# Transformer trunk: gated-convolution mixer, causal decay attention, two feed-forward blocks

A Trainium2 kernel in Tile, and a series of changes to it. Each change is traced through the code, then its result is given.

The kernel runs a gated-convolution mixer, a gated feed-forward block with a convolution, causal attention with a decay, and a second feed-forward block over 512 tokens of width 1024. The fp32 operands of the large projections are split into a high and a low part, and three TensorE products per pair accumulate in PSUM; the mixer and feed-forward output projections use a seven-product block scheme in `Seven`, two PSUM banks per unit. A `Line` lists weight units in order: `use` loads and starts units ahead within a cap, and generators in `pending` write the remaining pieces into the 12 "w" buffers when `mid` runs. In the mixer and feed-forward stages `in_order` pins ScalarE, VectorE and GpSimd each to code order, while matmuls and the DMAs issued from `nc.sync` are ordered by data, bank and slot dependencies. The residual passes between blocks through the DRAM tile `xsp`.

## The inputs

The reference program's inputs, by name, type and shape:

~~~text
x: float32 [1, 512, 1024]
attn_norm: float32 [2, 1024]
ffn_norm: float32 [2, 1024]
a_w_in: float32 [1, 1024, 3072]
a_conv: float32 [1, 3, 1024]
a_w_out: float32 [1, 1024, 1024]
kv_norm: float32 [1024]
w_kvf: float32 [1024, 2064]
b_f: float32 [16]
k_norm: float32 [64]
b_w_qg: float32 [1, 1024, 2048]
q_norm: float32 [1, 64]
b_w_out: float32 [1, 1024, 1024]
ffn_w_up: float32 [2, 1024, 5632]
ffn_conv: float32 [2, 3, 2816]
ffn_w_down: float32 [2, 2816, 1024]
~~~

## The kernel

This version passes the check below.

~~~python
from contextlib import ExitStack, contextmanager
import concourse.bass as bass
import concourse.tile as tile
from concourse import mybir
from concourse._compat import with_exitstack
F32 = mybir.dt.float32
F32R = mybir.dt.float32r
BF16 = mybir.dt.bfloat16
AF = mybir.ActivationFunctionType
ALU = mybir.AluOpType
PSUM = bass.MemoryType.PSUM
DRAM = bass.MemoryType.DRAM
P = 128
T = 512
D = 1024
KT = D // P
HT = T // 2
H = 16
NP = H // 2
HD = 64
DFF = 2816
JT = DFF // P
NB = T // P
EPS = 1e-6
PG = {"mix": 0, "ffn0": 8, "kv": 16, "attn": 24, "ffn1": 32}
PC_A = 40
PC_F = (64, 64 + 66)
PC_QN = 196
PC_KN = 197
PC_BF = 198
NPAR = 208
C_ID = 0
C_MASK = 128
C_E = 256
C_ET = 384
NCST = 384 + 1024
@with_exitstack
def trunk(ctx: ExitStack, tc: tile.TileContext, x_t, a_in, a_out, up0, down0, wk, wv, wf, wqg, b_out,
          up1, down1, par, cst, out_t):
    nc = tc.nc
    const = ctx.enter_context(tc.tile_pool(name="const", bufs=1))
    misc = ctx.enter_context(tc.tile_pool(name="misc", bufs=8))
    small = ctx.enter_context(tc.tile_pool(name="small", bufs=3))
    normed_ = ctx.enter_context(tc.tile_pool(name="norm", bufs=16))
    banks = {n: ctx.enter_context(tc.tile_pool(name=n, bufs=b, space=PSUM))
             for n, b in (("mm", 2), ("st", 4), ("at", 2))}
    dram = ctx.enter_context(tc.tile_pool(name="dram", bufs=1, space=DRAM))
    pool = {}
    def stage(*sizes):
        pools = ExitStack()
        pool.clear()
        for name, bufs in sizes:
            pool[name] = pools.enter_context(tc.tile_pool(name=name, bufs=bufs))
        return pools
    count = [0]
    def new(pool, tag, shape, dtype, **kw):
        count[0] += 1
        return pool.tile(shape, dtype, tag=tag, name=f"{tag}_{count[0]}", **kw)
    def G(dtype=F32):
        return new(pool["g"], "g", [P, T], dtype)
    def M(dtype=F32):
        return new(misc, "m", [P, T], dtype)
    def N():
        return new(normed_, "n", [P, T], F32R)
    def W(dtype=F32):
        return new(pool["w"], "w", [P, 2 * T], dtype)
    def R():
        return new(pool["raw"], "raw", [P, 2 * T], F32)
    def S():
        return new(pool["sum"], "sum", [P, 2 * T], F32)
    turn = [0]
    def bank(name):
        return new(banks[name], name, [P, T], F32)
    def mmps():
        turn[0] += 1
        return bank(("mm", "mm", "st", "st", "st", "st")[turn[0] % 6])
    pr = const.tile([P, NPAR], F32, tag="pr", name="pr")
    cs = const.tile([P, C_ET], F32, tag="cs", name="cs")
    dense = (("raw", 4), ("sum", 4), ("g", 32), ("w", 12))
    pools = stage(*dense)
    x = [G() for _ in range(KT)]
    ones = const.tile([P, P], F32R, tag="ones", name="ones")
    nc.vector.memset(ones.bitcast(F32), 1.0)
    busy = G(F32R)
    nc.vector.memset(busy.bitcast(F32), 0.0)
    idle = bank("at")
    one1 = const.tile([P, 16], F32, tag="one1", name="one1")
    nc.vector.memset(one1, 1.0)
    ident = cs[:, C_ID:C_ID + P]
    def parts(raw, n):
        step = 2 * T if "w" in pool else T
        for c0 in range(0, n, step):
            c1 = min(n, c0 + step)
            if step > T:
                hi, lo = W(F32R), W(F32R)
            else:
                hi, lo = new(pool["whi"], "whi", [P, T], F32R), new(pool["wlo"], "wlo", [P, T], F32R)
            w = c1 - c0
            nc.scalar.copy(out=hi[:, :w], in_=raw[:, c0:c1])
            nc.vector.tensor_tensor(out=lo[:, :w], in0=raw[:, c0:c1], in1=hi[:, :w].bitcast(F32), op=ALU.subtract)
            yield from ((hi[:, c:c + P], lo[:, c:c + P]) for c in range(0, w, P))
    def weights(src):
        raw = R()
        nc.sync.dma_start(out=raw, in_=src)
        yield from parts(raw, D)
    def mac(ps, lh, rh, first, last):
        for h in range(2):
            f = slice(h * T // 2, (h + 1) * T // 2)
            go, end = first and h == 0, last and h == 1
            nc.tensor.matmul(ps[:, f], lhsT=lh[0], rhs=rh[0][:, f], start=go, stop=False, skip_group_check=True)
            nc.tensor.matmul(ps[:, f], lhsT=lh[0], rhs=rh[1][:, f], start=False, stop=False, skip_group_check=True)
            nc.tensor.matmul(ps[:, f], lhsT=lh[1], rhs=rh[0][:, f], start=False, stop=end, skip_group_check=True)
    class Line:
        def __init__(self, ahead, loads):
            self.units, self.loaded, self.ready = [], 0, 0
            self.cap, self.rawcap = ahead, loads
            self.pending = []
        def add(self, unit):
            unit.line, unit.at = self, len(self.units)
            self.units.append(unit)
            return unit
        def load_to(self, n):
            while self.loaded < min(n, len(self.units)):
                self.units[self.loaded].load()
                self.loaded += 1
        def use(self, unit):
            need, k = 0, unit.at
            while k < len(self.units):
                need += self.units[k].size
                if need > self.cap and k > unit.at:
                    break
                k += 1
            self.load_to(k)
            while self.ready < k:
                self.pending.append(self.units[self.ready].prepare())
                next(self.pending[-1], None)
                self.ready += 1
            if unit.at + 1 == self.ready:
                self.mid()
            need, n = 0, self.ready
            while n < len(self.units):
                need += self.units[n].raws
                if need > self.rawcap:
                    break
                n += 1
            self.load_to(n)
        def mid(self):
            for p in self.pending:
                for _ in p:
                    pass
            self.pending = []
    class One:
        size, raws = 2, 1
        def __init__(self, src):
            self.src = src
        def load(self):
            self.raw = R()
            nc.sync.dma_start(out=self.raw, in_=self.src)
        def prepare(self):
            self.w = list(parts(self.raw, D))
            yield
    def gemm(unit, xs):
        unit.line.use(unit)
        unit.line.mid()
        ps = mmps()
        for k, w in enumerate(unit.w):
            mac(ps, w, xs[k], k == 0, k == KT - 1)
        return ps
    def gemm2(units, xs, hold=1):
        for unit in units:
            unit.line.use(unit)
            unit.line.mid()
        pss = [mmps() for _ in units]
        for ks in (range(KT - hold), range(KT - hold, KT)):
            for unit, ps in zip(units, pss):
                for k in ks:
                    mac(ps, unit.w[k], xs[k], k == 0, k == KT - 1)
        return pss
    def split(src, hi=None, lo=None, eng=None):
        hi = hi if hi is not None else G(F32R)
        lo = lo if lo is not None else G(F32R)
        nc.scalar.copy(out=hi, in_=src)
        (eng or nc.vector).tensor_tensor(out=lo, in0=src, in1=hi.bitcast(F32), op=ALU.subtract)
        return hi, lo
    def scaled_split(src, gain, at=None):
        hi, lo = at or (G(F32R), G(F32R))
        chain["split"] = nc.scalar.activation(out=hi, in_=src, func=AF.Copy, scale=gain)
        chain["low"] = nc.vector.scalar_tensor_tensor(out=lo, in0=src, scalar=gain, in1=hi.bitcast(F32),
                                                      op0=ALU.mult, op1=ALU.subtract)
        return hi, lo
    chain = {}
    def ordered(ins, to):
        if to is not None:
            tc.add_manual_dep(ins.ins, to.ins.name,
                              mybir.DependencyInfo(mybir.DependencyClass.NoSync, mybir.DependencyReason.DATA),
                              reason="table set")
        return ins
    @contextmanager
    def in_order(*engines):
        traced = nc.cur_bb.bb.instructions
        n = len(traced)
        yield
        for eng in engines:
            own = [i for i in list(traced)[n:] if i.engine == eng.engine]
            for a, b in zip(own[:-1], own[1:]):
                tc.add_manual_dep(b, a.name, mybir.DependencyInfo(mybir.DependencyClass.NoSync,
                                                                  mybir.DependencyReason.DATA), reason="in order")
    def use_exp_ln():
        ins = nc.scalar.preload_act_table_set("natural_log_exp_and_others")
        chain["set"] = ordered(ins, chain.get("silu"))
    def act_el(**kw):
        chain["exp"] = ordered(nc.scalar.activation(**kw), chain["set"])
    def act_silu(**kw):
        chain["silu"] = ordered(nc.scalar.activation(**kw), chain.get("exp"))
    def rsqrt(out, v, n, tmp):
        a, b = tmp
        act_el(out=a[:n], in_=v[:n], func=AF.Ln)
        act_el(out=a[:n], in_=a[:n], func=AF.Exp, scale=-0.5)
        nc.scalar.activation(out=b[:n], in_=a[:n], func=AF.Square)
        nc.vector.scalar_tensor_tensor(out=b[:n], in0=v[:n], scalar=-0.5, in1=b[:n], op0=ALU.mult, op1=ALU.mult)
        nc.vector.scalar_tensor_tensor(out=out[:n], in0=b[:n], scalar=1.5, in1=a[:n], op0=ALU.add, op1=ALU.mult)
    class Norm:
        def __init__(self, gain):
            self.gain = PG[gain]
            self.acc = None
            self.xs = []
        def add(self, k):
            self.split(k)
            self.square(k)
        def split(self, k):
            g = self.gain + k
            self.xs.append(scaled_split(x[k], pr[:, g:g + 1], (N(), N())))
        def square(self, k, eng=None):
            sq = M()
            nc.scalar.activation(out=sq, in_=x[k], func=AF.Square)
            if self.acc is not None:
                (eng or nc.gpsimd).tensor_tensor(out=sq, in0=sq, in1=self.acc, op=ALU.add)
            self.acc = sq
        def finish(self):
            ps = bank("at")
            hi, lo = split(self.acc, M(F32R), M(F32R))
            nc.tensor.matmul(ps, lhsT=ones, rhs=hi, start=True, stop=False)
            nc.tensor.matmul(ps, lhsT=ones, rhs=lo, start=False, stop=True)
            v = new(const, "v1", [P, T], F32, bufs=1)
            r = new(const, "r", [P, T], F32, bufs=1)
            nc.vector.tensor_scalar(out=v, in0=ps, scalar1=1.0 / D, scalar2=EPS, op0=ALU.mult, op1=ALU.add)
            rsqrt(r, v, P, (M(), M()))
            return r, v
    def blocks(t, n=HT):
        return t.rearrange("p (a c) -> p a c", c=n)
    def operands(f):
        t, v = S(), blocks(f)
        tv = blocks(t)
        nc.vector.tensor_tensor(out=tv[:, 0:2], in0=v[:, 0:4:3], in1=v[:, 1:2].to_broadcast([P, 2, HT]),
                                op=ALU.subtract)
        nc.vector.tensor_tensor(out=tv[:, 2], in0=tv[:, 1], in1=v[:, 0], op=ALU.add)
        nc.vector.tensor_tensor(out=tv[:, 3], in0=tv[:, 2], in1=v[:, 2], op=ALU.subtract)
        ops = {}
        for names, src in (("57", tv[:, 0:2]), ("13", v[:, 0:4:3]), ("64", tv[:, 2:4])):
            hi, lo = G(F32R), G(F32R)
            nc.scalar.copy(out=blocks(hi), in_=src)
            nc.vector.tensor_tensor(out=blocks(lo), in0=src, in1=blocks(hi).bitcast(F32), op=ALU.subtract)
            for h, n in enumerate(names):
                ops[n] = hi[:, h * HT:(h + 1) * HT], lo[:, h * HT:(h + 1) * HT]
        g = G(F32R)
        nc.scalar.copy(out=g[:, 0:HT], in_=v[:, 2])
        nc.vector.tensor_tensor(out=g[:, HT:T], in0=v[:, 2], in1=g[:, 0:HT].bitcast(F32), op=ALU.subtract)
        ops["2"] = g[:, 0:HT], g[:, HT:T]
        return ops
    class Seven:
        size, raws = 7, 2
        def __init__(self, src, n):
            self.n, self.src = n, src
            self.b = n * P
        def load(self):
            b = self.b
            self.raw = R(), R()
            for h, r in enumerate(self.raw):
                nc.sync.dma_start(out=r[:, 0:2 * b], in_=self.src[:, 2 * h * b:2 * (h + 1) * b])
        def prepare(self):
            b, (r0, r1) = self.b, self.raw
            s, s2 = S(), S()
            nc.gpsimd.tensor_tensor(out=blocks(s[:, 0:2 * b], b), in0=blocks(r0[:, 0:2 * b], b),
                                    in1=blocks(r1[:, b:2 * b], b).to_broadcast([P, 2, b]), op=ALU.add)
            nc.gpsimd.tensor_tensor(out=s2[:, 0:b], in0=s[:, 0:b], in1=r0[:, b:2 * b], op=ALU.add)
            nc.gpsimd.tensor_tensor(out=s2[:, b:2 * b], in0=s2[:, 0:b], in1=r1[:, 0:b], op=ALU.add)
            self.w = {}
            for names, raw in (("75", s), ("14", r0), ("63", s2), ("2", r1)):
                n = len(names) * b
                hi = W(F32R)
                lo = hi[:, n:2 * n] if len(names) == 1 else W(F32R)
                nc.scalar.copy(out=hi[:, 0:n], in_=raw[:, 0:n])
                nc.vector.tensor_tensor(out=lo[:, 0:n], in0=raw[:, 0:n], in1=hi[:, 0:n].bitcast(F32), op=ALU.subtract)
                for h, m in enumerate(names):
                    self.w[m] = hi[:, h * b:(h + 1) * b], lo[:, h * b:(h + 1) * b]
                if names == "14":
                    yield
        def go(self, names, xs, ks):
            l, r = slice(0, HT), slice(HT, T)
            for m in names:
                ps = {"1": self.b0[:, l], "2": self.b0[:, l], "5": self.b0[:, r], "3": self.b0[:, r],
                      "7": self.b1[:, l], "4": self.b1[:, l], "6": self.b1[:, r]}[m]
                for p in ks:
                    c = slice(p * P, (p + 1) * P)
                    wh, wl = (z[:, c] for z in self.w[m])
                    xh, xl = xs[p][m]
                    nc.tensor.matmul(ps, lhsT=wh, rhs=xh, start=m in "57" and p == 0, stop=False, skip_group_check=True)
                    nc.tensor.matmul(ps, lhsT=wh, rhs=xl, start=False, stop=False, skip_group_check=True)
                    nc.tensor.matmul(ps, lhsT=wl, rhs=xh, start=False, stop=p == self.n - 1, skip_group_check=True)
        def begin(self):
            self.b0, self.b1 = mmps(), mmps()
            self.s = M()
            self.v = M()
        def early(self, names, xs, ks):
            last = self.n - 1 in ks
            for m in names:
                self.go(m, xs, ks)
                if last and m == "5":
                    nc.scalar.copy(out=self.s[:, 0:HT], in_=self.b0[:, HT:T])
                if last and m == "7":
                    nc.scalar.copy(out=self.s[:, HT:T], in_=self.b1[:, 0:HT])
                if last and m == "1":
                    nc.scalar.copy(out=self.v[:, HT:T], in_=self.b0[:, 0:HT])
        def sums(self):
            nc.gpsimd.tensor_tensor(out=self.s[:, 0:HT], in0=self.s[:, 0:HT], in1=self.s[:, HT:T], op=ALU.add)
            nc.vector.tensor_tensor(out=self.v[:, 0:HT], in0=self.v[:, HT:T], in1=self.b1[:, HT:T], op=ALU.subtract)
            nc.gpsimd.tensor_tensor(out=self.v[:, HT:T], in0=self.s[:, 0:HT], in1=self.v[:, 0:HT], op=ALU.add)
        def late(self, names, xs):
            self.go(names, xs, range(self.n))
    def added(sv, old, new_):
        l, r = slice(0, HT), slice(HT, T)
        (o0, o1), (x0, x1) = old, new_
        nc.gpsimd.tensor_tensor(out=o0[:, r], in0=o0[:, r], in1=sv.v[:, l], op=ALU.add)
        nc.vector.tensor_tensor(out=x1, in0=o1, in1=sv.v, op=ALU.subtract)
        nc.vector.tensor_tensor(out=x1[:, l], in0=x1[:, l], in1=sv.b1[:, l], op=ALU.subtract)
        return o0
    def conv(src, col):
        y = M()
        nc.scalar.activation(out=y, in_=src, func=AF.Copy, scale=pr[:, col + 2:col + 3])
        nc.vector.scalar_tensor_tensor(out=y[:, 1:T], in0=src[:, 0:T - 1], scalar=pr[:, col + 1:col + 2],
                                       in1=y[:, 1:T], op0=ALU.mult, op1=ALU.add)
        nc.vector.scalar_tensor_tensor(out=y[:, 2:T], in0=src[:, 0:T - 2], scalar=pr[:, col:col + 1],
                                       in1=y[:, 2:T], op0=ALU.mult, op1=ALU.add)
        return y
    def back(m, src=None):
        t = new(misc, "ld", [P, T], F32, bufs=3)
        nc.sync.dma_start(out=t, in_=(src or xsp)[m])
        return t
    def project(src, hs, norm, pss):
        for m in range(KT):
            if m < len(pss):
                ps = pss[m]
            else:
                ps = gemm(src[m], hs)
            old = back(m)
            x[m] = G()
            nc.vector.tensor_tensor(out=x[m], in0=ps, in1=old, op=ALU.add)
            if norm is not None:
                norm.add(m)
            nc.sync.dma_start(out=xsp[m], in_=x[m])
    class Project:
        def __init__(self, line, src, n):
            self.n = n
            self.sevens = [line.add(Seven(z, n)) for z in src]
        def run(self, xs, norm, last=False, hold=False, old=None):
            n, sevens = self.n, self.sevens
            if hold:
                for sv, names in zip(sevens[:2], ("5716", "571")):
                    sv.line.use(sv)
                    sv.begin()
                    sv.early(names, xs, range(n - 1))
                for sv, names in zip(sevens[:2], ("5716", "571")):
                    sv.early(names, xs, (n - 1,))
            for q, sv in enumerate(sevens):
                if hold and q < 2:
                    if q == 1:
                        sv.early("6", xs, range(n))
                else:
                    sv.line.use(sv)
                    sv.begin()
                    sv.early("5716", xs, range(n))
                sv.line.mid()
                olds = [back(m, old) for m in (2 * q, 2 * q + 1)]
                sv.sums()
                sv.late("342", xs)
                self.end(q, sv, norm, last, olds)
        def end(self, q, sv, norm, last, old):
            l, r = slice(0, HT), slice(HT, T)
            m0, m1 = 2 * q, 2 * q + 1
            for m in (m0, m1):
                x[m] = G()
            o0 = added(sv, old, (x[m0], x[m1]))
            if last:
                nc.scalar.dma_start(out=out_t[m1], in_=x[m1])
            if last and q == KT // 2 - 1:
                for f, eng in ((r, nc.scalar), (l, nc.sync)):
                    nc.vector.tensor_tensor(out=x[m0][:, f], in0=sv.b0[:, f], in1=o0[:, f], op=ALU.add)
                    eng.dma_start(out=out_t[m0][:, f], in_=x[m0][:, f])
            else:
                nc.vector.tensor_tensor(out=x[m0], in0=sv.b0, in1=o0, op=ALU.add)
                if last:
                    nc.sync.dma_start(out=out_t[m0], in_=x[m0])
            for m in (m0, m1):
                if norm is not None:
                    norm.add(m)
                if not last:
                    nc.sync.dma_start(out=xsp[m], in_=x[m])
    def half(f, k):
        return f[:, (k % 2) * T:(k % 2 + 1) * T]
    def mixer(line, norm, nxt, first):
        tiles_ = {}
        for i, c in [(1, 0), (1, 1), (1, 2)] + [(i, c) for i in range(2, KT) for c in range(3)]:
            tiles_[i, c] = line.add(One(a_in[i, c]))
        out = Project(line, a_out, KT // 2)
        seq = ffn_line(line, up0, down0)
        bu = []
        for i in range(KT):
            ph, pc, pb = first if i == 0 else (None, None, None)
            if i == 1:
                ph = early
            elif i:
                ph = gemm(tiles_[i, 0], norm.xs)
            if i == 0:
                early = gemm(tiles_[1, 0], norm.xs)
                r, _ = norm.finish()
                r2 = M()
                nc.scalar.activation(out=r2, in_=r, func=AF.Square)
            hr = M()
            nc.vector.tensor_tensor(out=hr, in0=ph, in1=r2, op=ALU.mult)
            if pc is None:
                pc = gemm(tiles_[i, 1], norm.xs)
            ch = M()
            nc.vector.tensor_tensor(out=ch, in0=pc, in1=hr, op=ALU.mult)
            u = conv(ch, PC_A + 3 * i)
            nc.gpsimd.tensor_tensor(out=u, in0=u, in1=r, op=ALU.mult)
            if pb is None:
                pb = gemm(tiles_[i, 2], norm.xs)
            if i % 2 == 0:
                f = S()
            nc.vector.tensor_tensor(out=half(f, i), in0=pb, in1=u, op=ALU.mult)
            if i % 2:
                bu.append(operands(f))
        out.run(bu, nxt, hold=True, old=x_t)
        return seq
    def ffn_line(line, up, down):
        seq, k0 = [], 0
        for j in range(JT):
            seq.append(("up", j, [line.add(One(up[j, c])) for c in range(2)]))
            if j in (6, 14, JT - 1):
                n = (j + 1) // 2 - k0
                seq.append(("down", j, Project(line, [z[:, 4 * k0 * P:4 * (k0 + n) * P] for z in down], n)))
                k0 += n
        return seq
    def ffn(seq, col, norm, nxt, last=False):
        r = None
        us, late = [], None
        for kind, j, w in seq:
            if kind == "down":
                if j < JT - 1:
                    w.run(us, None)
                    us = []
                else:
                    late()
                    w.run(us, nxt, last=last, hold=True)
                continue
            if late:
                late()
                late = None
            if j == 0:
                pa, pg = gemm2(w, norm.xs)
                r, _ = norm.finish()
            else:
                pa = gemm(w[0], norm.xs)
            a = M()
            nc.vector.tensor_tensor(out=a, in0=pa, in1=r, op=ALU.mult)
            y = conv(a, col + 3 * j)
            act_silu(out=y, in_=y, func=AF.Silu)
            if j > 0:
                pg = gemm(w[1], norm.xs)
            g = M()
            nc.vector.tensor_tensor(out=g, in0=pg, in1=r, op=ALU.mult)
            if j % 2 == 0:
                f = S()
            def late(g=g, y=y, j=j, f=f):
                nc.gpsimd.tensor_tensor(out=half(f, j), in0=g, in1=y, op=ALU.mult)
                if j % 2:
                    us.append(operands(f))
    def attention(norm, nxt_norm):
        xkv = norm.xs
        use_exp_ln()
        csp = dram.tile([H, T], F32, tag="csp", name="csp")
        et0 = G(F32R)
        et1 = G(F32R)
        etf = [M(), M()]
        E = const.tile([P, P], F32R, tag="E", name="E")
        identb = const.tile([P, P], BF16, tag="identb", name="identb")
        maskb = const.tile([P, P], BF16, tag="maskb", name="maskb")
        nc.vector.tensor_copy(out=E, in_=cs[:, C_E:C_E + P])
        nc.vector.tensor_copy(out=identb, in_=ident)
        nc.vector.tensor_copy(out=maskb, in_=cs[:, C_MASK:C_MASK + P])
        for q, (a, b) in enumerate(zip(etf, (et0, et1))):
            nc.sync.dma_start(out=a, in_=cst[:, C_ET + q * T:C_ET + (q + 1) * T])
            nc.vector.tensor_copy(out=b, in_=a)
        def ET(t):
            return (et0, et1)[t // 4][:, (t % 4) * P:(t % 4 + 1) * P]
        qg = const.tile([P, 16], F32, tag="qg", name="qg")[:, 0:1]
        nc.vector.tensor_scalar_mul(out=qg, in0=pr[:, PC_QN:PC_QN + 1], scalar1=HD ** -0.5)
        kg = pr[:, PC_KN:PC_KN + 1]
        wfr = M()
        nc.sync.dma_start(out=wfr[:, 0:KT * H], in_=wf)
        whl = G(F32R)[:, 0:KT * 48].rearrange("p (k c) -> p k c", c=48)
        nc.vector.memset(whl.bitcast(F32), 0.0)
        wfv = wfr[:, 0:KT * H].rearrange("p (k h) -> p k h", h=H)
        nc.vector.tensor_copy(out=whl[:, :, 0:H], in_=wfv)
        nc.vector.tensor_tensor(out=whl[:, :, 32:48], in0=wfv, in1=whl[:, :, 0:H].bitcast(F32), op=ALU.subtract)
        vs = [[] for _ in range(NB)]
        r = rt = None
        for half in range(2):
            pv = [bank(n) for n in (("mm", "mm", "st", "st"), ("st", "st", "mm", "mm"))[half]]
            for u in range(4):
                raw = R()
                nc.sync.dma_start(out=raw, in_=wv[half, u])
                w = []
                for c in (0, T):
                    hi = new(pool["whi"], "whi", [P, T], F32R)
                    lo = new(pool["wlo"], "wlo", [P, T], F32R)
                    nc.scalar.copy(out=hi, in_=raw[:, c:c + T])
                    nc.vector.tensor_tensor(out=lo, in0=raw[:, c:c + T], in1=hi.bitcast(F32), op=ALU.subtract)
                    w.append((hi, lo))
                def step(t, k2):
                    k = 2 * u + k2
                    q = slice(t * P, (t + 1) * P)
                    mac(pv[t], (xkv[k][0][:, q], xkv[k][1][:, q]), w[k2], k == 0, k == KT - 1)
                if u < 3:
                    for k2 in range(2):
                        for t in range(NB):
                            step(t, k2)
                    if half == 0 and u == 1:
                        r, v1 = norm.finish()
                    if half == 0 and u == 2:
                        rt = const.tile([P, 16], F32, tag="rt", name="rt")[:, 0:NB]
                        tp = bank("st")
                        for i in range(NB):
                            nc.tensor.transpose(out=tp[:, i * H:(i + 1) * H], in_=r[:H, i * P:(i + 1) * P],
                                                identity=ident[:H, :H])
                        nc.vector.tensor_copy(out=rt, in_=tp[:, 0:NB * H].rearrange("p (i h) -> p i h", h=H)[:, :, 0])
                else:
                    for t in range(NB):
                        for k2 in range(2):
                            step(t, k2)
            for t in range(NB):
                for e in range(2):
                    v = G(F32R)
                    vs[t].append(v)
                    v = v.rearrange("p (c s d) -> p c s d", s=2, d=HD)
                    src = pv[t][:, e * 256:e * 256 + 256].rearrange("p (c d) -> p c d", d=HD)
                    nc.scalar.activation(out=v[:, :, e], in_=src, func=AF.Copy, scale=rt[:, t:t + 1])
                    nc.vector.scalar_tensor_tensor(out=v[:, :, 1 - e], in0=src, scalar=rt[:, t:t + 1],
                                                   in1=v[:, :, e].bitcast(F32), op0=ALU.mult, op1=ALU.subtract)
        pf = bank("at")
        for k in range(KT):
            nc.tensor.matmul(pf[:48], lhsT=whl[:, k, :], rhs=xkv[k][0], start=k == 0, stop=False)
            nc.tensor.matmul(pf[:48], lhsT=whl[:, k, :], rhs=xkv[k][1], start=False, stop=k == KT - 1)
        z, a, b = M(), M(), M()
        nc.scalar.copy(out=z[:H], in_=pf[32:48])
        nc.vector.tensor_tensor(out=z[:H], in0=pf[:H], in1=z[:H], op=ALU.add)
        nc.vector.tensor_tensor(out=z[:H], in0=z[:H], in1=r[:H], op=ALU.mult)
        nc.vector.tensor_scalar_add(out=z[:H], in0=z[:H], scalar1=pr[:H, PC_BF:PC_BF + 1])
        nc.scalar.activation(out=a[:H], in_=z[:H], func=AF.Abs)
        act_el(out=a[:H], in_=a[:H], func=AF.Exp, scale=-1.0)
        nc.vector.tensor_scalar_add(out=b[:H], in0=a[:H], scalar1=1.0)
        nc.vector.tensor_scalar(out=z[:H], in0=z[:H], scalar1=-1.0, scalar2=0.0, op0=ALU.mult, op1=ALU.max)
        c = M()
        nc.vector.tensor_scalar_add(out=c[:H], in0=b[:H], scalar1=-1.0)
        nc.vector.tensor_tensor(out=a[:H], in0=a[:H], in1=c[:H], op=ALU.subtract)
        act_el(out=b[:H], in_=b[:H], func=AF.Ln)
        act_el(out=c[:H], in_=b[:H], func=AF.Exp, scale=-1.0)
        nc.vector.tensor_tensor(out=a[:H], in0=a[:H], in1=c[:H], op=ALU.mult)
        nc.vector.tensor_tensor(out=a[:H], in0=a[:H], in1=b[:H], op=ALU.add)
        nc.vector.tensor_tensor(out=z[:H], in0=z[:H], in1=a[:H], op=ALU.add)
        cc = M()
        nc.vector.tensor_tensor_scan(out=cc[:H], data0=z[:H], data1=z[:H], initial=0.0,
                                     op0=ALU.add, op1=ALU.bypass)
        nc.sync.dma_start(out=csp, in_=cc[:H])
        cq = const.tile([P, NB, H], F32, tag="cq", name="cq")
        def own_decay():
            tp = bank("st")
            for i in range(NB):
                nc.tensor.transpose(out=tp[:, i * H:(i + 1) * H], in_=cc[:H, i * P:(i + 1) * P],
                                    identity=ident[:H, :H])
            nc.vector.tensor_scalar_mul(out=cq.rearrange("p i h -> p (i h)"), in0=tp[:, 0:NB * H], scalar1=-1.0)
        waiting, jobs = [], []
        def later(n, fn):
            waiting.append([n, fn])
        def tick():
            for w in list(waiting):
                w[0] -= 1
                if w[0] <= 0:
                    waiting.remove(w)
                    w[1]()
        class Job:
            def __init__(self, src, xs, done, ks=None):
                self.src, self.xs, self.done = src, xs, done
                self.w, self.ps, self.k = None, None, 0
            def load(self):
                if self.w is None:
                    self.w = list(weights(self.src))
        def fill(n):
            while n > 0:
                able = [j for j in jobs[:2] if j.k < len(j.xs)]
                if able:
                    j = able[0]
                    if j.k == 0:
                        j.load()
                        j.ps = bank("mm")
                        if len(jobs) > 1 and j is jobs[0]:
                            jobs[1].load()
                    mac(j.ps, j.w[j.k], j.xs[j.k], j.k == 0, j.k == KT - 1)
                    j.k += 1
                    if j.k == KT:
                        jobs.remove(j)
                        j.done(j.ps)
                n -= 1
                tick()
        later(19, own_decay)
        ev = G()[:H]
        nc.vector.tensor_scalar_mul(out=ev, in0=v1[:H], scalar1=EPS)
        def raw_head(ps, at=None):
            raw = at or G()
            nc.scalar.copy(out=raw, in_=ps)
            sq = M()
            nc.scalar.activation(out=sq, in_=ps, func=AF.Square)
            return raw, split(sq, M(F32R), M(F32R), nc.gpsimd)
        def sums(pss, m, sq, first, last):
            nc.tensor.matmul(pss[:H], lhsT=E[:, m * H:(m + 1) * H], rhs=sq[0], start=first, stop=False)
            nc.tensor.matmul(pss[:H], lhsT=E[:, m * H:(m + 1) * H], rhs=sq[1], start=False, stop=last)
        ys = []
        for _ in range(3):
            yy = G(F32R)
            nc.vector.memset(yy.bitcast(F32), 0.0)
            ys.append(yy)
        def roots(pss, yy):
            v, a = M(), M()
            nc.vector.scalar_tensor_tensor(out=v[:H], in0=pss[:H], scalar=1.0 / HD, in1=ev, op0=ALU.mult, op1=ALU.add)
            y = M()
            rsqrt(y, v, H, (a, M()))
            nc.vector.tensor_copy(out=yy[:H], in_=y[:H])
            nc.vector.tensor_tensor(out=yy[32:48], in0=y[:H], in1=yy[:H].bitcast(F32), op=ALU.subtract)
        def normed(raw, yy, t, gain, eng=None):
            ps = bank("st")
            nc.tensor.matmul(ps, lhsT=ET(t), rhs=yy, start=True, stop=True)
            k = M()
            nc.vector.scalar_tensor_tensor(out=k, in0=raw, scalar=gain, in1=ps, op0=ALU.mult, op1=ALU.mult)
            return split(k, eng=eng or nc.gpsimd)
        kraw, qraw, qsq, sgs = {}, {}, {}, {}
        pss = bank("at")
        def k_done(m):
            def fn(ps):
                kraw[m], sq = raw_head(ps)
                def follow():
                    sums(pss, m, sq, m == 0, m == NP - 1)
                    if m == NP - 1:
                        roots(pss, ys[2])
                later(9, follow)
            return fn
        def q_done(t):
            def fn(ps):
                qraw[t], qsq[t] = raw_head(ps, N().bitcast(F32))
            return fn
        def q_norm(u):
            q = bank("st")
            for t in (2 * u, 2 * u + 1):
                sums(q, t, qsq[t], t % 2 == 0, t % 2 == 1)
            roots(q, ys[u % 2])
        def g_done(t):
            def fn(ps):
                sg = G()
                nc.vector.tensor_tensor(out=sg, in0=ps, in1=r, op=ALU.mult)
                act_el(out=sg, in_=sg, func=AF.Exp, scale=-1.0)
                act_el(out=sg, in_=sg, func=AF.Ln, bias=one1[:, 0:1], scale=1.0)
                act_el(out=sg, in_=sg, func=AF.Exp, scale=-1.0)
                sgs[t] = sg
            return fn
        xq = []
        for m in range(NP):
            jobs.append(Job(wk[m], xkv, k_done(m)))
        queue = [("q", t) for t in range(4)]
        for t in range(NP):
            queue.append(("g", t))
            if t + 4 < NP:
                queue.append(("q", t + 4))
        for kind, t in queue:
            jobs.append(Job(wqg["qg".index(kind), t], xq, (q_done if kind == "q" else g_done)(t)))
        for m in range(NP):
            fill(KT)
            xq.append(scaled_split(back(m), pr[:, PG["attn"] + m:PG["attn"] + m + 1], (N(), N()) if m > 2 else None))
        rows = (slice(0, HD), slice(HD, P))
        og = []
        class Pair:
            def __init__(self, t):
                self.t = t
                self.sA = [new(pool["s"], "s", [P, T], F32) for _ in range(2)]
                self.sB = [new(pool["s"], "s", [P, T], F32) for _ in range(2)]
                self.sC = new(pool["s"], "s", [P, T], F32)
                self.mx, self.bb, self.sm = (new(small, tag, [P, 4, NB], F32)[:, 0:2] for tag in ("mx", "bb", "sm"))
            def at(self, e, i):
                if i == 3:
                    return self.sA[e]
                if i == 2:
                    return self.sB[e][:, 0:384]
                if i == 0:
                    return self.sB[e][:, 384:512]
                return self.sC[:, 256 * e:256 * e + 256]
            def decay(self, q, k):
                self.q, self.k = q, k
                self.nck = []
                for e in range(2):
                    n = new(misc, "ld", [P, T], F32, bufs=3)
                    nc.sync.dma_start(out=n, in_=csp[2 * self.t + e].partition_broadcast(P))
                    self.nck.append(n)
            def scores(self, i):
                (qh, ql), (kh, kl) = self.q, self.k
                w = (i + 1) * P
                q = slice(i * P, w)
                pss = [bank("st"), bank("st")]
                for n, (lt, rt_) in enumerate(((qh, kh), (qh, kl), (ql, kh))):
                    for e in range(2):
                        nc.tensor.matmul(pss[e][:, 0:w], lhsT=lt[rows[e], q], rhs=rt_[rows[e], 0:w],
                                         start=n == 0, stop=False)
                for e in range(2):
                    nc.tensor.matmul(pss[e][:, q], lhsT=identb, rhs=maskb, start=False, stop=True)
                    nc.vector.tensor_tensor_reduce(out=self.at(e, i), in0=pss[e][:, 0:w], in1=self.nck[e][:, 0:w],
                                                   op0=ALU.add, op1=ALU.max, scale=1.0, scalar=-3.0e38,
                                                   accum_out=self.mx[:, e, i:i + 1])
            def softmax(self, i):
                cqt = cq[:, i, 2 * self.t:2 * self.t + 2]
                mx, bb, sm = (z[:, :, i] for z in (self.mx, self.bb, self.sm))
                nc.vector.tensor_tensor(out=mx, in0=mx, in1=cqt, op=ALU.add)
                nc.vector.tensor_tensor(out=bb, in0=cqt, in1=mx, op=ALU.subtract)
                for e in range(2):
                    s = self.at(e, i)
                    act_el(out=s, in_=s, func=AF.Exp, bias=bb[:, e:e + 1], scale=1.0, accum_out=sm[:, e:e + 1])
                nc.vector.reciprocal(out=sm, in_=sm)
                for e in range(2):
                    s = self.at(e, i)
                    nc.gpsimd.tensor_scalar(out=s, in0=s, scalar1=sm[:, e:e + 1], scalar2=1.0,
                                            op0=ALU.mult, op1=ALU.mult)
            def transposed(self, cols):
                ps = bank("st")
                for e, j, c0 in cols:
                    for i in range(j, NB):
                        d = c0 + (i - j) * P
                        nc.tensor.transpose(out=ps[:, d:d + P], in_=self.at(e, i)[:, j * P:(j + 1) * P],
                                            identity=ident)
                return split(ps, new(pool["pt"], "pt", [P, T], F32R), new(pool["pt"], "pt", [P, T], F32R))
            def pv(self, e, j, c0, hl, first=False, last=False):
                n = T - j * P
                half, c = divmod(self.t, 4)
                v = vs[j][2 * half + e][:, c * P:c * P + P]
                for q in range(2):
                    nc.tensor.matmul(self.po[e][:, j * P:T], lhsT=v, rhs=hl[q][:, c0:c0 + n],
                                     start=first and q == 0, stop=last and q == 1)
            def gate(self):
                o = M()
                for e in range(2):
                    nc.scalar.copy(out=o[rows[e]], in_=self.po[e][rows[1 - e]])
                for e in range(2):
                    nc.vector.tensor_tensor(out=o[rows[e]], in0=self.po[e][rows[e]], in1=o[rows[e]], op=ALU.add)
                nc.gpsimd.tensor_tensor(out=o, in0=o, in1=sgs[self.t], op=ALU.mult)
                gated = split(o, eng=nc.gpsimd if self.t < NP - 2 else nc.vector)
                if self.t < NP - 1:
                    later(1, lambda: og.append(gated))
                else:
                    ends.append(gated)
        kept, ends = [], []
        for m in range(2):
            jobs.append(Job(b_out[m], og, kept.append))
        def need(d, t):
            while t not in d:
                fill(1)
            return d[t]
        need(qraw, 1)
        fill(5)
        q_norm(0)
        fill(5)
        k_ = normed(kraw[0], ys[2], 0, kg)
        fill(4)
        q_ = normed(qraw[0], ys[0], 0, qg[:, 0:1])
        fill(3)
        cur = None
        for t in range(NP + 1):
            more = t + 1 < NP
            prev, cur = cur, Pair(t) if t < NP else None
            if prev:
                prev.po = [bank("at"), bank("at")]
            if cur:
                cur.decay(q_, k_)
                cur.scores(0)
            if more and t % 2 == 1:
                need(qraw, t + 2)
                q_norm((t + 1) // 2)
            if prev:
                a0 = prev.transposed([(0, 0, 0)])
            fill(1)
            if cur:
                cur.scores(1)
            if prev:
                a1 = prev.transposed([(0, 1, 0), (0, 3, 384)])
                prev.pv(0, 0, 0, a0, first=True)
            if cur:
                cur.softmax(1)
                cur.scores(2)
            if prev:
                b0 = prev.transposed([(1, 0, 0)])
            if cur:
                cur.softmax(2)
            if prev:
                c2 = prev.transposed([(0, 2, 0), (1, 2, 256)])
                prev.pv(0, 1, 0, a1)
                prev.pv(0, 3, 384, a1)
                b1 = prev.transposed([(1, 1, 0), (1, 3, 384)])
            fill(2)
            if cur:
                cur.softmax(0)
                cur.scores(3)
                cur.softmax(3)
            fill(2)
            if prev:
                prev.pv(1, 0, 0, b0, first=True)
            fill(1)
            if more:
                q_ = normed(qraw[t + 1], ys[(t + 1) // 2 % 2], t + 1, qg[:, 0:1], nc.vector)
                k_ = normed(kraw[t + 1], ys[2], t + 1, kg)
            fill(1)
            if prev:
                prev.pv(0, 2, 0, c2, last=True)
                prev.pv(1, 2, 256, c2)
            fill(1)
            if prev:
                prev.pv(1, 1, 0, b1)
                prev.pv(1, 3, 384, b1, last=True)
            fill(6)
            if prev:
                need(sgs, t - 1)
                prev.gate()
        fill(2 * KT)
        w2 = list(weights(b_out[2]))
        ps2 = bank("st")
        for k in range(KT - 1):
            mac(ps2, w2[k], og[k], k == 0, False)
        og.append(ends[0])
        fill(2)
        mac(ps2, w2[KT - 1], og[KT - 1], False, True)
        kept.append(ps2)
        line = Line(8, 2)
        project([line.add(One(z)) if m >= len(kept) else None for m, z in enumerate(b_out)], og, nxt_norm, kept)
    use_exp_ln()
    xsp = dram.tile([KT, P, T], F32, tag="xsp", name="xsp")
    for _ in range(9):
        nc.tensor.matmul(idle, lhsT=ones, rhs=busy, start=True, stop=True)
    n1 = Norm("mix")
    first = [mmps() for _ in range(3)]
    raws = [[G() for _ in range(2)] for _ in range(3)]
    def load_x(k):
        nc.sync.dma_start(out=x[k], in_=x_t[k])
    def load_w(i, c):
        nc.sync.dma_start(out=raws[i][c], in_=a_in[0, i][:, c * T:(c + 1) * T])
    nc.sync.dma_start(out=pr, in_=par)
    load_x(0)
    for i in range(3):
        load_w(i, 0)
    load_x(1)
    load_x(2)
    for i in range(3):
        load_w(i, 1)
    for k in range(3, KT):
        load_x(k)
    nc.gpsimd.dma_start(out=cs, in_=cst[:, 0:C_ET])
    ws = [[], [], []]
    def split_w(i):
        rw = raws[i][len(ws[i]) // 4]
        hi, lo = split(rw)
        ws[i].extend((hi[:, c:c + P], lo[:, c:c + P]) for c in range(0, T, P))
    with in_order(nc.scalar, nc.vector):
        for k in range(KT):
            n1.split(k)
            for i in range(3):
                if k in (0, 2):
                    split_w(i)
                mac(first[i], ws[i][k], n1.xs[k], k == 0, k == KT - 1)
    pinned = nc.scalar, nc.vector, nc.gpsimd
    n2 = Norm("ffn0")
    line = Line(14, 4)
    n3 = Norm("kv")
    with tc.issue_after(chain["split"].ins), tc.issue_after(chain["low"].ins), in_order(*pinned):
        for k in range(KT):
            n1.square(k, nc.vector)
            x[k] = None
        seq = mixer(line, n1, n2, first)
        ffn(seq, PC_F[0], n2, n3)
    pools.close()
    n4 = Norm("ffn1")
    with stage(("raw", 3), ("whi", 4), ("wlo", 4), ("g", 42), ("pt", 6), ("s", 10)):
        attention(n3, n4)
    with stage(*dense):
        with in_order(*pinned):
            ffn(ffn_line(Line(14, 4), up1, down1), PC_F[1], n4, None, last=True)
def kernel(**inputs):
    import numpy as np
    import concourse.bacc as _bacc
    from concourse.bass_utils import run_bass_kernel_spmd as _run
    f = np.float32
    inp = {k: np.asarray(v) for k, v in inputs.items()}
    def tiles(w):
        k, m = w.shape
        return w.reshape(k // P, P, m // P, P).transpose(2, 1, 0, 3).reshape(m // P, P, k)
    def pairs(w, cuts):
        t = tiles(w)
        t = t.reshape(t.shape[0] // 2, 2, P, -1, 2, P)
        a = [t[:, i, :, c0:c1, e].reshape(t.shape[0], P, -1)
             for c0, c1 in zip(cuts[:-1], cuts[1:]) for i, e in ((0, 0), (1, 1), (0, 1), (1, 0))]
        return np.concatenate(a, axis=2)
    def columns(v):
        return v.reshape(-1, P).T
    arrays = {}
    arrays["x_t"] = inp["x"][0].T.reshape(KT, P, T)
    w = tiles(inp["a_w_in"][0]).reshape(3, KT, P, D)
    arrays["a_in"] = np.stack([w[2], w[1], w[0]], axis=1)
    arrays["a_out"] = pairs(inp["a_w_out"][0], (0, KT // 2))
    for l in range(2):
        u = tiles(inp["ffn_w_up"][l]).reshape(2, JT, P, D)
        arrays[f"up{l}"] = np.stack([u[0], u[1]], axis=1)
        arrays[f"down{l}"] = pairs(inp["ffn_w_down"][l], (0, 3, 7, JT // 2))
    wkvf = inp["w_kvf"]
    arrays["wk"] = tiles(wkvf[:, :D])
    arrays["wv"] = (wkvf[:, D:2 * D].reshape(4, 2, P, 2, 4, 2, HD).transpose(3, 0, 2, 1, 5, 4, 6)
                    .reshape(2, 4, P, 2 * T))
    arrays["wf"] = wkvf[:, 2 * D:].reshape(KT, P, H).transpose(1, 0, 2).reshape(P, KT * H)
    arrays["wqg"] = tiles(inp["b_w_qg"][0]).reshape(2, NP, P, D)
    arrays["b_out"] = tiles(inp["b_w_out"][0])
    par = np.zeros((P, NPAR), f)
    for name, v in (("mix", inp["attn_norm"][0]), ("ffn0", inp["ffn_norm"][0]), ("kv", inp["kv_norm"]),
                    ("attn", inp["attn_norm"][1]), ("ffn1", inp["ffn_norm"][1])):
        par[:, PG[name]:PG[name] + KT] = columns(v)
    par[:, PC_A:PC_A + 24] = inp["a_conv"][0].reshape(3, KT, P).transpose(2, 1, 0).reshape(P, 24)
    for l in range(2):
        par[:, PC_F[l]:PC_F[l] + 66] = inp["ffn_conv"][l].reshape(3, JT, P).transpose(2, 1, 0).reshape(P, 66)
    par[:, PC_QN] = np.concatenate([inp["q_norm"][0]] * 2)
    par[:, PC_KN] = np.concatenate([inp["k_norm"]] * 2)
    par[:H, PC_BF] = inp["b_f"]
    arrays["par"] = par
    cst = np.zeros((P, NCST), f)
    cst[:, C_ID:C_ID + P] = np.eye(P)
    cst[:, C_MASK:C_MASK + P] = np.triu(np.ones((P, P)), 1) * -1.0e30
    for t in range(NP):
        for e in range(2):
            cst[64 * e:64 * e + 64, C_E + t * H + 2 * t + e] = 1.0
            for row in (0, 32):
                cst[row + 2 * t + e, C_ET + t * P + 64 * e:C_ET + t * P + 64 * e + 64] = 1.0
    arrays["cst"] = cst
    arrays = {k: np.ascontiguousarray(v) for k, v in arrays.items()}
    nc = _bacc.Bacc("TRN2", target_bir_lowering=False, num_devices=1)
    order = ["x_t", "a_in", "a_out", "up0", "down0", "wk", "wv", "wf", "wqg", "b_out", "up1", "down1", "par", "cst"]
    args = [nc.dram_tensor(k, arrays[k].shape, F32, kind="ExternalInput").ap() for k in order]
    args.append(nc.dram_tensor("out_t", (KT, P, T), F32, kind="ExternalOutput").ap())
    with tile.TileContext(nc) as tc:
        trunk(tc, *args)
    r = _run(nc, [arrays], core_ids=[0])
    got = np.asarray(r.results[0]["out_t"])
    return np.ascontiguousarray(got.reshape(D, T).T)[None]
~~~

## The check

Each version is built for the chip and then run in the instruction-level simulator with its race detector on. The run must end, and the outputs must be finite and agree with the reference within bounds. A version can fail by a data race (a PSUM bank conflict among them), a semaphore race, a deadlock, NaN or inf, wrong values, a read of memory that it has not written, or a refusal by the build. The simulator fills memory that was never written with NaN and refuses most reads of bytes that still belong to an earlier tile. Tile gives a tile its slot at its first write; tiles of one tag take their slots in the order in which the code first writes them, while other ready work may be reordered; a deadlock over slots is found when the kernel is built.

## Change 1, to the kernel above

~~~diff
--- before.py
+++ after.py
@@ -123,8 +123,8 @@
             while self.loaded < min(n, len(self.units)):
                 self.units[self.loaded].load()
                 self.loaded += 1
-        def use(self, unit):
-            need, k = 0, unit.at
+        def use(self, unit, since=None):
+            need, k = 0, (since or unit).at
             while k < len(self.units):
                 need += self.units[k].size
                 if need > self.cap and k > unit.at:
@@ -135,8 +135,6 @@
                 self.pending.append(self.units[self.ready].prepare())
                 next(self.pending[-1], None)
                 self.ready += 1
-            if unit.at + 1 == self.ready:
-                self.mid()
             need, n = 0, self.ready
             while n < len(self.units):
                 need += self.units[n].raws
@@ -144,6 +142,9 @@
                     break
                 n += 1
             self.load_to(n)
+        def step(self):
+            for p in self.pending:
+                next(p, None)
         def mid(self):
             for p in self.pending:
                 for _ in p:
@@ -285,7 +286,7 @@
             nc.gpsimd.tensor_tensor(out=s2[:, 0:b], in0=s[:, 0:b], in1=r0[:, b:2 * b], op=ALU.add)
             nc.gpsimd.tensor_tensor(out=s2[:, b:2 * b], in0=s2[:, 0:b], in1=r1[:, 0:b], op=ALU.add)
             self.w = {}
-            for names, raw in (("75", s), ("14", r0), ("63", s2), ("2", r1)):
+            for names, raw in (("14", r0), ("75", s), ("63", s2), ("2", r1)):
                 n = len(names) * b
                 hi = W(F32R)
                 lo = hi[:, n:2 * n] if len(names) == 1 else W(F32R)
@@ -293,7 +294,7 @@
                 nc.vector.tensor_tensor(out=lo[:, 0:n], in0=raw[:, 0:n], in1=hi[:, 0:n].bitcast(F32), op=ALU.subtract)
                 for h, m in enumerate(names):
                     self.w[m] = hi[:, h * b:(h + 1) * b], lo[:, h * b:(h + 1) * b]
-                if names == "14":
+                if names in ("14", "75"):
                     yield
         def go(self, names, xs, ks):
             l, r = slice(0, HT), slice(HT, T)
@@ -304,7 +305,7 @@
                     c = slice(p * P, (p + 1) * P)
                     wh, wl = (z[:, c] for z in self.w[m])
                     xh, xl = xs[p][m]
-                    nc.tensor.matmul(ps, lhsT=wh, rhs=xh, start=m in "57" and p == 0, stop=False, skip_group_check=True)
+                    nc.tensor.matmul(ps, lhsT=wh, rhs=xh, start=m in "17" and p == 0, stop=False, skip_group_check=True)
                     nc.tensor.matmul(ps, lhsT=wh, rhs=xl, start=False, stop=False, skip_group_check=True)
                     nc.tensor.matmul(ps, lhsT=wl, rhs=xh, start=False, stop=p == self.n - 1, skip_group_check=True)
         def begin(self):
@@ -365,24 +366,27 @@
         def run(self, xs, norm, last=False, hold=False, old=None):
             n, sevens = self.n, self.sevens
             if hold:
-                for sv, names in zip(sevens[:2], ("5716", "571")):
-                    sv.line.use(sv)
+                for sv, names in zip(sevens[:2], ("1576", "157")):
+                    sv.line.use(sv, sevens[0])
+                    if sv is sevens[1]:
+                        sv.line.step()
                     sv.begin()
                     sv.early(names, xs, range(n - 1))
-                for sv, names in zip(sevens[:2], ("5716", "571")):
+                for sv, names in zip(sevens[:2], ("1576", "157")):
                     sv.early(names, xs, (n - 1,))
             for q, sv in enumerate(sevens):
                 if hold and q < 2:
                     if q == 1:
+                        sv.line.use(sv)
                         sv.early("6", xs, range(n))
                 else:
                     sv.line.use(sv)
                     sv.begin()
-                    sv.early("5716", xs, range(n))
+                    sv.early("1576", xs, range(n))
                 sv.line.mid()
                 olds = [back(m, old) for m in (2 * q, 2 * q + 1)]
                 sv.sums()
-                sv.late("342", xs)
+                sv.late("234", xs)
                 self.end(q, sv, norm, last, olds)
         def end(self, q, sv, norm, last, old):
             l, r = slice(0, HT), slice(HT, T)
@@ -446,7 +450,7 @@
         seq, k0 = [], 0
         for j in range(JT):
             seq.append(("up", j, [line.add(One(up[j, c])) for c in range(2)]))
-            if j in (6, 14, JT - 1):
+            if j in (8, 16, JT - 1):
                 n = (j + 1) // 2 - k0
                 seq.append(("down", j, Project(line, [z[:, 4 * k0 * P:4 * (k0 + n) * P] for z in down], n)))
                 k0 += n
@@ -930,7 +934,7 @@
     for l in range(2):
         u = tiles(inp["ffn_w_up"][l]).reshape(2, JT, P, D)
         arrays[f"up{l}"] = np.stack([u[0], u[1]], axis=1)
-        arrays[f"down{l}"] = pairs(inp["ffn_w_down"][l], (0, 3, 7, JT // 2))
+        arrays[f"down{l}"] = pairs(inp["ffn_w_down"][l], (0, 4, 8, JT // 2))
     wkvf = inp["w_kvf"]
     arrays["wk"] = tiles(wkvf[:, :D])
     arrays["wv"] = (wkvf[:, D:2 * D].reshape(4, 2, P, 2, 4, 2, HD).transpose(3, 0, 2, 1, 5, 4, 6)
~~~

The change has `Seven.prepare` make pieces "14" before "75" with a second `yield`, moves `start` to "1" and "7", drops `use`'s own `mid`, adds `since` and `step`, and recuts the down groups. Two things are to be checked: whether `self.w` holds every piece `go` reads when it reads it, and whether the `start=True` matmul of each of `b0` and `b1` precedes all others into that bank.

`gemm` calls `unit.line.mid()` after `use`, and three plain units before a projection `use` counts 2+2+2+7 = 13 against 14. So `sevens[0]` is complete before `run`. In the hold loop `use(sv, sevens[0])` counts 14 and writes "14" of `sevens[1]`; its second call stops at 21, and `step` adds "75", so "1", "5", "7" exist. The `mid` of `q == 0` adds "63" and "2" before `early("6", ...)`. Later Sevens are started by one `use` and finished by that iteration's `mid`. Buffers held are 7+2+2 = 11; the last early products free "75" of `sevens[0]`, and `mid` reaches 5+7 = 12 of 12. Where `use` counts 13, the thirteenth buffer is freed by matmuls that do not wait behind it: those of the plain unit in use, or "5" and "7" of a projection's last Seven, where the waiting write is VectorE's, so ScalarE still makes the bank copy between "1" and "5".

Pieces "1", "5", "2", "3" go to `b0`; "7", "6", "4" go to `b1`. Orders "1576" and "157" put "1" and "7" at `p == 0` first in their banks. The Trainium skill's PSUM page says this clears the whole bank's bits, so "5" and "6" overwrite and `late` accumulates.

The recut gives n = 4, 4, 3, which matches cuts 0, 4, 8, 11; 2b = 1024 columns fit `R()`.

Verdict: it passes the check.

Result: the version passed the check.

## Change 2, on top of change 1

~~~diff
--- before.py
+++ after.py
@@ -254,8 +254,8 @@
         tv = blocks(t)
         nc.vector.tensor_tensor(out=tv[:, 0:2], in0=v[:, 0:4:3], in1=v[:, 1:2].to_broadcast([P, 2, HT]),
                                 op=ALU.subtract)
-        nc.vector.tensor_tensor(out=tv[:, 2], in0=tv[:, 1], in1=v[:, 0], op=ALU.add)
-        nc.vector.tensor_tensor(out=tv[:, 3], in0=tv[:, 2], in1=v[:, 2], op=ALU.subtract)
+        for out, in0, in1 in ((2, tv[:, 1], v[:, 0]), (3, tv[:, 2], v[:, 2])):
+            nc.vector.scalar_tensor_tensor(out=tv[:, out], in0=in0, scalar=-1.0, in1=in1, op0=ALU.mult, op1=ALU.subtract)
         ops = {}
         for names, src in (("57", tv[:, 0:2]), ("13", v[:, 0:4:3]), ("64", tv[:, 2:4])):
             hi, lo = G(F32R), G(F32R)
@@ -300,7 +300,7 @@
             l, r = slice(0, HT), slice(HT, T)
             for m in names:
                 ps = {"1": self.b0[:, l], "2": self.b0[:, l], "5": self.b0[:, r], "3": self.b0[:, r],
-                      "7": self.b1[:, l], "4": self.b1[:, l], "6": self.b1[:, r]}[m]
+                      "7": self.b1[:, r], "4": self.b1[:, r], "6": self.b1[:, l]}[m]
                 for p in ks:
                     c = slice(p * P, (p + 1) * P)
                     wh, wl = (z[:, c] for z in self.w[m])
@@ -310,22 +310,19 @@
                     nc.tensor.matmul(ps, lhsT=wl, rhs=xh, start=False, stop=p == self.n - 1, skip_group_check=True)
         def begin(self):
             self.b0, self.b1 = mmps(), mmps()
-            self.s = M()
-            self.v = M()
         def early(self, names, xs, ks):
-            last = self.n - 1 in ks
             for m in names:
                 self.go(m, xs, ks)
-                if last and m == "5":
-                    nc.scalar.copy(out=self.s[:, 0:HT], in_=self.b0[:, HT:T])
-                if last and m == "7":
-                    nc.scalar.copy(out=self.s[:, HT:T], in_=self.b1[:, 0:HT])
-                if last and m == "1":
-                    nc.scalar.copy(out=self.v[:, HT:T], in_=self.b0[:, 0:HT])
+                if self.n - 1 in ks and m in "56":
+                    s = M()
+                    nc.scalar.copy(out=s, in_=self.b0 if m == "5" else self.b1)
+                    if m == "5":
+                        self.v = s
+                    else:
+                        self.s = s
         def sums(self):
-            nc.gpsimd.tensor_tensor(out=self.s[:, 0:HT], in0=self.s[:, 0:HT], in1=self.s[:, HT:T], op=ALU.add)
-            nc.vector.tensor_tensor(out=self.v[:, 0:HT], in0=self.v[:, HT:T], in1=self.b1[:, HT:T], op=ALU.subtract)
-            nc.gpsimd.tensor_tensor(out=self.v[:, HT:T], in0=self.s[:, 0:HT], in1=self.v[:, 0:HT], op=ALU.add)
+            nc.vector.tensor_tensor(out=self.v, in0=self.v, in1=self.s, op=ALU.add)
+            nc.gpsimd.tensor_tensor(out=self.v[:, HT:T], in0=self.v[:, 0:HT], in1=self.v[:, HT:T], op=ALU.add)
         def late(self, names, xs):
             self.go(names, xs, range(self.n))
     def added(sv, old, new_):
@@ -333,7 +330,7 @@
         (o0, o1), (x0, x1) = old, new_
         nc.gpsimd.tensor_tensor(out=o0[:, r], in0=o0[:, r], in1=sv.v[:, l], op=ALU.add)
         nc.vector.tensor_tensor(out=x1, in0=o1, in1=sv.v, op=ALU.subtract)
-        nc.vector.tensor_tensor(out=x1[:, l], in0=x1[:, l], in1=sv.b1[:, l], op=ALU.subtract)
+        nc.vector.tensor_tensor(out=x1[:, l], in0=x1[:, l], in1=sv.b1[:, r], op=ALU.subtract)
         return o0
     def conv(src, col):
         y = M()
~~~

The change negates the "6" operand, swaps the halves of `b1`, and replaces three half-bank copies by two whole-bank copies that `sums` adds. Two things are to be checked: whether the signs and column halves in `operands`, `go`, `sums` and `added` together give the same products, and whether each whole-bank copy follows both early products of its bank and precedes the `late` matmuls into it.

`operands` still sets tv1 = v3 − v1. The new loop gives tv2 = −tv1 − v0, the old value negated, and tv3 = −tv2 − v2 = v3 − v1 + v0 − v2, the old value. Only "6" changes sign. With P6 for the old product, the copies hold [P1 | P5] and [−P6 | P7]. `sums` forms [P1 − P6 | P5 + P7], then puts the sum of both halves on the right, which are the two halves `self.v` had before. `late` adds "4" beside P7 in the right half of `b1`, and `added` subtracts `sv.b1[:, r]` = P7 + P4. Bank `b0` keeps P1 + P2 and P5 + P3.

The copy of `b0` is issued after "5" with p = n−1, and "1" precedes "5" in both name strings. The copy of `b1` follows "6"; for the held `sevens[1]` that is `early("6", xs, range(n))`, after both passes of "7". The pass over `range(n - 1)` copies nothing. `late` comes after `early` in every branch, so its writes wait for these reads. "7" still clears `b1` first, so "6" overwrites.

Verdict: it passes the check.

Result: the version passed the check.

## Change 3, on top of change 2

~~~diff
--- before.py
+++ after.py
@@ -127,7 +127,7 @@
             need, k = 0, (since or unit).at
             while k < len(self.units):
                 need += self.units[k].size
-                if need > self.cap and k > unit.at:
+                if need > self.cap and k > (since or unit).at + 1:
                     break
                 k += 1
             self.load_to(k)
@@ -142,6 +142,9 @@
                     break
                 n += 1
             self.load_to(n)
+        def use_next(self, unit):
+            if unit.at + 1 < len(self.units):
+                self.use(self.units[unit.at + 1])
         def step(self):
             for p in self.pending:
                 next(p, None)
@@ -374,18 +377,22 @@
             for q, sv in enumerate(sevens):
                 if hold and q < 2:
                     if q == 1:
-                        sv.line.use(sv)
                         sv.early("6", xs, range(n))
                 else:
-                    sv.line.use(sv)
+                    if q == 0:
+                        sv.line.use(sv)
                     sv.begin()
                     sv.early("1576", xs, range(n))
+                if q:
+                    self.store(q - 1, norm, last)
                 sv.line.mid()
                 olds = [back(m, old) for m in (2 * q, 2 * q + 1)]
                 sv.sums()
                 sv.late("234", xs)
-                self.end(q, sv, norm, last, olds)
-        def end(self, q, sv, norm, last, old):
+                sv.line.use_next(sv)
+                self.end(q, sv, last, olds)
+            self.store(q, norm, last)
+        def end(self, q, sv, last, old):
             l, r = slice(0, HT), slice(HT, T)
             m0, m1 = 2 * q, 2 * q + 1
             for m in (m0, m1):
@@ -401,11 +408,12 @@
                 nc.vector.tensor_tensor(out=x[m0], in0=sv.b0, in1=o0, op=ALU.add)
                 if last:
                     nc.sync.dma_start(out=out_t[m0], in_=x[m0])
-            for m in (m0, m1):
+        def store(self, q, norm, last):
+            for m in (2 * q, 2 * q + 1):
+                if not last:
+                    nc.sync.dma_start(out=xsp[m], in_=x[m])
                 if norm is not None:
                     norm.add(m)
-                if not last:
-                    nc.sync.dma_start(out=xsp[m], in_=x[m])
     def half(f, k):
         return f[:, (k % 2) * T:(k % 2 + 1) * T]
     def mixer(line, norm, nxt, first):
@@ -891,7 +899,7 @@
                 mac(first[i], ws[i][k], n1.xs[k], k == 0, k == KT - 1)
     pinned = nc.scalar, nc.vector, nc.gpsimd
     n2 = Norm("ffn0")
-    line = Line(14, 4)
+    line = Line(12, 4)
     n3 = Norm("kv")
     with tc.issue_after(chain["split"].ins), tc.issue_after(chain["low"].ins), in_order(*pinned):
         for k in range(KT):
@@ -905,7 +913,7 @@
         attention(n3, n4)
     with stage(*dense):
         with in_order(*pinned):
-            ffn(ffn_line(Line(14, 4), up1, down1), PC_F[1], n4, None, last=True)
+            ffn(ffn_line(Line(12, 4), up1, down1), PC_F[1], n4, None, last=True)
 def kernel(**inputs):
     import numpy as np
     import concourse.bacc as _bacc
~~~

The change prepares following units through `use_next` before `end`, defers the `xsp` stores and `norm.add` to `store`, one `Seven` later, and lowers the `Line` cap to 12. Two things are to be checked: whether each "w" buffer that early preparation needs is freed without waiting on later pinned instructions, and whether every `x[m]` stays live until `store` has read it without exhausting the "g" buffers.

At each `mid` in `run` the current Seven's "5" and "7" products are issued, so its "75" pair is freed by matmuls alone: at most 5+7 = 12 of 12 buffers. Besides pieces and matmuls from earlier code, `late` needs only the scalar copies of `b0` and `b1`, which stand earlier in scalar order, and frees the other five before `use_next` must write. The new test admits two Sevens although 14 exceeds 12, and stops at 21, so 7+2 are held. Ahead of the last Seven 7+2+2 = 11 passes and 13 stops. After the mixer's last Seven `use` counts six plain units: four buffers are held and eight more fit, 12 of 12. Their matmuls read `norm.xs`, which the final `store` writes behind `use_next`, but none of them has to run for the 12 to fit.

`end(q)` writes `x[2 * q]` and `x[2 * q + 1]`; `store(q)` runs before `end(q + 1)`, the last one after the loop, and no entry is replaced between. Four operand sets take 4 × 7 = 28 "g" buffers and two Sevens' outputs four: 32 of 32. `end(2)` reuses buffers whose readers in `store(0)` are all earlier code.

Verdict: it passes the check.

Result: the version passed the check.

## Change 4, on top of change 1

~~~diff
--- before.py
+++ after.py
@@ -367,7 +367,7 @@
             n, sevens = self.n, self.sevens
             if hold:
                 for sv, names in zip(sevens[:2], ("1576", "157")):
-                    sv.line.use(sv, sevens[0])
+                    sv.line.use(sv)
                     if sv is sevens[1]:
                         sv.line.step()
                     sv.begin()
~~~

The change makes the hold loop of `Project.run` call `use(sv)` without `since`, so each call counts its cap from its own unit. Two things are to be checked: whether the 12 "w" buffers suffice for all pieces that `use`, `step` and `mid` write before `late` frees those of `sevens[0]`, and whether `sevens[1]` has pieces "1", "5" and "7" when `early` reads them.

`sevens[0]` of the mixer enters the hold loop whole, with 7 of 12 "w" buffers. `use(sevens[0])` counts 7+7 = 14 and writes "14" of `sevens[1]`: 9. `use(sevens[1])` now also counts 14 from its own unit and writes "14" of `sevens[2]`: 11, with two generators in `pending`. `step` advances both. The scalar copy into `hi` of "75" for `sevens[1]` takes the twelfth buffer; the vector subtract into `lo` needs a thirteenth.

Every "14", and "63" and "2" of `sevens[0]`, still serve `late`. Its "75" serves "5" at p = n−1, which writes `b0` after `nc.scalar.copy(out=self.v[:, HT:T], in_=self.b0[:, 0:HT])`; two engines' accesses to one bank of one tile are serialised in code order. `in_order` puts that copy behind the scalar copy for "75" of `sevens[2]`, whose buffer comes after the missing `lo`. So `lo` waits for "5", "5" for the bank copy, and the bank copy for a buffer behind `lo`.

At the second place the names "1", "5" and "7" are all set, but the low half of "75" never gets a slot. The next `R()` and `back` loads stall behind it.

Verdict: it deadlocks.

Result: the version deadlocked.

~~~text
DeadlockException: Deadlock detected!
Tile ld_264_1956 (needed by I-1957, InstDMACopy from kernel.py::348) is waiting for a slot of tag 'ld' of pool 'misc' (bufs=3); all of that tag's slots are held by ld_253_1878, ld_254_1880, ld_263_1954.
Tile w_240_1799 (needed by I-1801, InstTensorTensor from kernel.py::294) is waiting for a slot of tag 'w' of pool 'w' (bufs=12); all of that tag's slots are held by w_200_1537, w_201_1538, w_204_1545, w_205_1546, w_206_1549, w_207_1550, w_208_1553, w_225_1737, w_226_1738, w_235_1790, w_236_1791, w_239_1798.
Tile raw_237_1794 (needed by I-1795, InstDMACopy from kernel.py::159) is waiting for a slot of tag 'raw' of pool 'raw' (bufs=4); all of that tag's slots are held by raw_181_1302, raw_203_1542, raw_227_1741, raw_228_1742.
[cut]
~~~
